# A change to a kernel

A Trainium2 kernel in Tile. Each change is traced through the code before it is run; then its result is given, and at the end why.

## The inputs

From the reference program:

~~~python
D_MODEL = 1024
BATCH = 1
SEQ = 512
DEPTH = 1
GDN_HEADS = 4
GDN_HEAD_DIM = 128
GDN_WIDTH = GDN_HEADS * GDN_HEAD_DIM
GDN_CONV = 4
GDN_CHUNK = 64
DIL_HEADS = 8
DIL_HEAD_DIM = 64
DIL_WIDTH = DIL_HEADS * DIL_HEAD_DIM
DIL_PATTERNS = ((128, 1), (512, 4), (2048, 16))
BAND_BLOCK = 128
MIX_WIDTH = GDN_WIDTH + DIL_WIDTH
IN_COLS = 3 * GDN_WIDTH + GDN_WIDTH + 2 * GDN_HEADS + 3 * DIL_WIDTH
D_FF = 2816
FFN_CONV = 3
EPS = 1e-6
DEPTH_2 = 2
GRID_W = 64
CTX_LEN = 256
EXPAND = 2
D_INNER = EXPAND * D_MODEL
HG_HEAD_DIM = 128
HG_HEADS = D_INNER // HG_HEAD_DIM
HG_STREAMS = 5
FT_GROUPS = 8
FT_GROUP_DIM = D_INNER // FT_GROUPS
CHUNK = 64
N_MIXERS = 2
N_HGRN = (DEPTH_2 + 1) // 2
N_FOURIER = DEPTH_2 // 2
_drawn_inputs = setup_inputs
def setup_inputs(seed=0):
    out = dict(first_inputs(seed))
    for name, value in second_inputs(seed + 1).items():
        if name != "x":
            out[name + "_2"] = value
    return out
def setup_inputs(seed=0):
    import zlib
    import numpy as np
    out = dict(_drawn_inputs(seed))
    spreads = {}
    factors = {'norm1_w': 3.5,
     'gdn_norm_w': 6.387,
     'norm2_w': 4.152,
     'final_norm_w': 2.822,
     'ctx_2': 8.0,
     'c_ctx_2': 8.0,
     'ada_b_2': 5.586,
     'norm_g_2': 3.419,
     'hg_lb_logits_2': 6.839,
     'hg_norm_g_2': 6.336}
    for name, (base, spread) in spreads.items():
        noise = np.random.default_rng([zlib.crc32(name.encode()), seed]).standard_normal(out[name].shape)
        drawn = base * np.exp(spread * noise) if base else spread * noise
        out[name] = __import__('jax').numpy.asarray(drawn.astype(out[name].dtype))
    for name, factor in factors.items():
        out[name] = (out[name] * factor).astype(out[name].dtype)
    return out
~~~

## The kernel

This version passes the check below. Parts that the changes do not touch are left out, as marked.

~~~python
from contextlib import ExitStack
import concourse.bass as bass
import concourse.tile as tile
from concourse import mybir
from concourse._compat import with_exitstack
F32 = mybir.dt.float32
F32R = mybir.dt.float32r
I32 = mybir.dt.int32
U32 = mybir.dt.uint32
AF = mybir.ActivationFunctionType
ALU = mybir.AluOpType
PSUM = bass.MemoryType.PSUM
P = 128
T = 512
TB = 4
D = 1024
KD = 8
TC = 256
EPS = 1e-6
FF_GROUPS = (5, 5, 4, 4, 4)
N_FF = 22
VEC = {}
# ... lines 23 to 30 left out
VEC_N = _off
CST_N = 1440
OUT_SHAPE = (512, 1024)
def sub_ap(t, off, dims):
    return bass.AP(t.tensor, t.offset + off, [list(t.ap[0])] + [list(d) for d in dims])
@with_exitstack
def hybrid_kernel(ctx: ExitStack, tc: tile.TileContext, A: dict, out: bass.AP, dbg=None):
    nc = tc.nc
    act, dve, pool, pe = nc.scalar, nc.vector, nc.gpsimd, nc.tensor
    const = ctx.enter_context(tc.tile_pool(name="const", bufs=1))
    acts = ctx.enter_context(tc.tile_pool(name="acts", bufs=1))
    sm = ctx.enter_context(tc.tile_pool(name="sm", bufs=4))
    wk = ctx.enter_context(tc.tile_pool(name="wk", bufs=2))
    psp = ctx.enter_context(tc.tile_pool(name="psp", bufs=2, space=PSUM))
    pst = ctx.enter_context(tc.tile_pool(name="pst", bufs=2, space=PSUM))
    drp = ctx.enter_context(tc.tile_pool(name="drp", bufs=1, space=bass.MemoryType.DRAM))
    std = [drp.tile([P, 256], F32, name=f"std{h}") for h in range(16)]
    bg = ExitStack()
    adp = bg.enter_context(tc.tile_pool(name="adp", bufs=1, side="right"))
    def dump(name, ap):
        if dbg is not None and name in dbg:
            nc.sync.dma_start(dbg[name], ap)
    call = const.tile([P, CST_N + VEC_N + 512], F32, name="call")
    cst = call[:, 0:CST_N]
    vec = call[:, CST_N:CST_N + VEC_N]
    aux = call[:, CST_N + VEC_N:]
    nc.sync.dma_start(vec, A["vec"])
    def V(name, i=0, n=1):
        o, w = VEC[name]
        return vec[:, o + i:o + i + n]
    ident = cst[:, 0:128]
    ones = cst[:, 128:256]
    triu = cst[:, 256:384]
    def lmask(l):
        return cst[:, 384 + 128 * l:512 + 128 * l]
    def cmask(l):
        return cst[:, 1280 + 32 * l:1312 + 32 * l]
    def pt():
        return pst.tile([P, T], F32, name="pt", tag="pt")
    def v4(ap):
        return ap.rearrange("p (a b) -> p a b", a=TB)
    def b4(ap):
        return ap.unsqueeze(1).broadcast_to([P, TB, ap.shape[-1]])
    def col4(ap):
        return ap.unsqueeze(2).broadcast_to([P, ap.shape[-1], 128])
    def rsqrt(src, n, scale, eps, name):
        v = sm.tile([P, n], F32, name=name + "_v", tag=f"rs_v{n}")
        y = sm.tile([P, n], F32, name=name + "_y", tag=f"rs_y{n}")
        u = sm.tile([P, n], F32, name=name + "_u", tag=f"rs_u{n}")
        dve.tensor_scalar(v, src, float(scale), float(eps), ALU.mult, ALU.add)
        dve.tensor_scalar(y.bitcast(I32), v.bitcast(I32), 1, None, ALU.logical_shift_right)
        dve.tensor_scalar(y.bitcast(I32), y.bitcast(I32), -1, 0x5F3759DF, ALU.mult, ALU.add)
        for _ in range(3):
            dve.tensor_tensor(u, y, y, ALU.mult)
            dve.scalar_tensor_tensor(u, u, -0.5, v, ALU.mult, ALU.mult)
            dve.scalar_tensor_tensor(y, u, 1.5, y, ALU.add, ALU.mult)
        return y
    def bcast_rows(cols, ps=None):
        dg = wk.tile([P, TB, 128], F32, name="dg", tag="dg")
        dve.tensor_tensor(dg, b4(ident), col4(cols), ALU.mult)
        ps = pt() if ps is None else ps
        pe.matmul(ps, ones, dg.rearrange("p a b -> p (a b)"), start=True, stop=True)
        return ps
    def split(src, hi, lo, bias=None):
        if bias is None:
            act.activation(hi, src, AF.Copy)
            dve.tensor_tensor(lo, src, hi.bitcast(F32), ALU.subtract)
        else:
            act.activation(hi, src, AF.Identity, bias=bias)
            dve.scalar_tensor_tensor(lo, src, bias, hi.bitcast(F32), ALU.add, ALU.subtract)
    wst = {}
    def wload(src, n=1024, pre="w"):
        wp, nb = wst["pool"], wst["bufs"] if pre == "w" else 2
        w = []
        for i in range(0, n, 512):
            m = min(512, n - i)
            raw = wp.tile([P, m], F32, name="wraw", tag=pre + "raw", bufs=nb)
            nc.sync.dma_start(raw, src[:, i:i + m])
            hi = wp.tile([P, m], F32R, name="whi", tag=pre + "hi", bufs=nb)
            lo = wp.tile([P, m], F32R, name="wlo", tag=pre + "lo", bufs=nb)
            act.activation(hi, raw, AF.Copy)
            pool.tensor_tensor(lo, raw, hi.bitcast(F32), ALU.subtract)
            w.append((hi, lo))
        return w
    def wk_(w, k):
        s = slice((k % 4) * 128, (k % 4 + 1) * 128)
        return w[k // 4][0][:, s], w[k // 4][1][:, s]
    def mm3(ps, whi, wlo, hhi, hlo, first, last):
        pe.matmul(ps, whi, hhi, start=first, stop=False)
        pe.matmul(ps, whi, hlo, start=False, stop=False)
        pe.matmul(ps, wlo, hhi, start=False, stop=last)
    def proj(w, hhi, hlo, nk=KD, n=T, tag="pp"):
        ps = psp.tile([P, T], F32, name=tag, tag="pp")
        for k in range(nk):
            mm3(ps[:, 0:n], *wk_(w, k), hhi[k], hlo[k], k == 0, k == nk - 1)
        return ps
    def norm_cols(xs):
        acc = [wk.tile([P, T], F32, name=f"nacc{j}", tag="cv") for j in range(2)]
        for k in range(KD):
# ... lines 130 to 132 left out
            else:
                sq = wk.tile([P, T], F32, name="nsq", tag="nsq")
                act.activation(sq, xs[k], AF.Square)
                (dve if k % 2 else pool).tensor_tensor(a, a, sq, ALU.add)
        ps = pt()
# ... lines 138 to 141 left out
    def norm2_rows(xs, wcol):
        acc = wk.tile([P, T], F32, name="nacc", tag="cv")
        acw = wk.tile([P, T], F32, name="nacw", tag="cv")
        act.activation(acc, xs[0], AF.Square)
        act.activation(acw, xs[0], AF.Square, scale=wcol(0))
        for k in range(1, KD):
            sq = wk.tile([P, T], F32, name="nsq", tag="nsq")
            act.activation(sq, xs[k], AF.Square)
            dve.tensor_tensor(acc, acc, sq, ALU.add)
            sw = wk.tile([P, T], F32, name="nsw", tag="th")
            act.activation(sw, xs[k], AF.Square, scale=wcol(k))
            pool.tensor_tensor(acw, acw, sw, ALU.add)
        ps = pt()
# ... lines 155 to 158 left out
        m2 = sm.tile([P, TB], F32, name="m2", tag="qsc")
# ... lines 160 to 165 left out
    def norm_split(xs, wcol, hhi, hlo, shcol=None):
        rb = bcast_rows(norm_cols(xs))
        for k in range(KD):
            h = wk.tile([P, T], F32, name="nh", tag="nsq")
            dve.scalar_tensor_tensor(h, xs[k], wcol(k), rb, ALU.mult, ALU.mult)
            split(h, hhi[k], hlo[k], None if shcol is None else shcol(k))
    def act_pair(nk=KD, n=T, nm="h"):
        return [[acts.tile([P, n], F32R, name=f"{nm}{c}{k}", tag=f"a{c}{k}", bufs=1) for k in range(nk)] for c in ("hi", "lo")]
# ... lines 174 to 176 left out
    wst.update(pool=b1.enter_context(tc.tile_pool(name="wpa", bufs=2)), bufs=4)
    yp = b1.enter_context(tc.tile_pool(name="yp", bufs=1))
    ap_ = b1.enter_context(tc.tile_pool(name="ap", bufs=1))
    gp = b1.enter_context(tc.tile_pool(name="gp", bufs=1))
    x0 = [yp.tile([P, T], F32, name=f"x0_{k}", tag=f"y{k}") for k in range(KD)]
    bar = gp.tile([P, 64], F32, name="bar")
# ... lines 183 to 187 left out
    atab = ap_.tile([P, T], F32, name="atab")
# ... lines 189 to 193 left out
    r1b = gp.tile([P, T], F32, name="r1b")
    act.activation(r1b, bcast_rows(norm_cols(x0)), AF.Copy)
    y32 = [yp.tile([P, T], F32, name=f"y{k}", tag=f"y{k}") for k in range(KD)]
    bahi = gp.tile([P, 64], F32R, name="bahi")
    balo = gp.tile([P, 64], F32R, name="balo")
# ... lines 199 to 202 left out
    ba = gp.tile([P, T], F32, name="ba", tag="kn", bufs=2)[0:8]
# ... lines 204 to 207 left out
    gates = gp.tile([P, TB, 8], F32, name="gates")
    dve.tensor_copy(gates, pg[:, 0:32].rearrange("p (a b) -> p a b", a=TB))
    def gt(name):
        return gp.tile([P, TB, 4], F32, name=name)
# ... lines 212 to 233 left out
    ea = gp.tile([P, 4], F32, name="ea")
# ... lines 235 to 242 left out
    def v16(ap):
        return ap.rearrange("p (a b) -> p a b", a=TB)
# ... lines 245 to 255 left out
    def conv_silu(ps, ci, dst):
        w = lambda i: hvec[:, ci * 4 + i:ci * 4 + i + 1]
        x = wk.tile([P, T], F32, name="cx", tag="nsq")
        dve.tensor_tensor(x, ps, r1b, ALU.mult)
        cv = wk.tile([P, T], F32, name="cv", tag="cv")
        act.activation(cv, x, AF.Copy, scale=w(3))
        for s in (1, 2, 3):
            dve.scalar_tensor_tensor(cv[:, s:], x[:, 0:T - s], w(3 - s), cv[:, s:], ALU.mult, ALU.add)
        th = wk.tile([P, T], F32, name="th", tag="th")
        act.activation(th, cv, AF.Tanh)
        dve.scalar_tensor_tensor(dst, th, 1.0, cv, ALU.add, ALU.mult)
    def silu2(ps, dst):
        th = wk.tile([P, T], F32, name="th", tag="th")
        act.activation(th, ps, AF.Tanh, scale=0.5)
        dve.scalar_tensor_tensor(dst, th, 1.0, ps, ALU.add, ALU.mult)
    def g512(name, tag, bufs=1):
        return gp.tile([P, T], F32, name=name, tag=tag, bufs=bufs)
    def pp():
        return psp.tile([P, T], F32, name="pp", tag="pp")
    def gdn_in(h):
# ... lines 276 to 279 left out
        tg = wk.tile([P, TB, 128], F32, name="tg", tag="dg")
# ... lines 281 to 283 left out
        E = g512("E", "E")
# ... lines 285 to 287 left out
        act.activation(E, E, AF.Exp)
        qd = g512("qd", "qd", 2)
        act.activation(qd, gr, AF.Exp)
        for b in range(TB):
            s = slice(b * 128, (b + 1) * 128)
            dve.scalar_tensor_tensor(E[:, s], E[:, s], beta[:, b, h:h + 1], triu, ALU.mult, ALU.mult)
        pstat = pp()
        for j, s in enumerate((q, k)):
            sq = wk.tile([P, T], F32, name="nsq", tag="nsq")
            act.activation(sq, s, AF.Square)
            for b in range(TB):
                pe.matmul(pstat[:, j * 4 + b:j * 4 + b + 1], sq[:, b * 128:(b + 1) * 128], ones[:, 0:1], start=True, stop=True)
        rs = rsqrt(pstat[:, 0:8], 8, 1.0, EPS, "l2")
        qsc = sm.tile([P, TB], F32, name="qsc", tag="qsc")
        dve.tensor_scalar(qsc, rs[:, 0:4], 128.0 ** -0.5, None, ALU.mult)
        rkb = bcast_rows(rs[:, 4:8], pp())
        kn = g512("kn", "kn", 2)
        dve.tensor_tensor(kn, k, rkb, ALU.mult)
        pkk = pp()
        for b in range(TB):
            s = slice(b * 128, (b + 1) * 128)
            pe.matmul(pkk[:, s], kn[:, s], kn[:, s], start=True, stop=True)
        LT = g512("LT", "LT", 2)
        dve.tensor_tensor(LT, pkk, E, ALU.mult)
        pqk = pp()
        for b in range(TB):
            s = slice(b * 128, (b + 1) * 128)
            pe.matmul(pqk[:, s], kn[:, s], q[:, s], start=True, stop=True)
        at = g512("at", "at", 2)
        dve.tensor_tensor(at, pqk, E, ALU.mult)
        dve.tensor_tensor(qd, qd, q, ALU.mult)
        v = g512("gv", "gv", 2)
        conv_silu(proj(wload(A["w_in"][8 + h]), hhi, hlo), 8 + h, v)
        zs = g512("zs", "zs", 2)
        dve.tensor_tensor(zs, proj(wload(A["w_in"][12 + h]), hhi, hlo), r1b, ALU.mult)
        silu2(zs, zs)
        return kn, v, qd, at, LT, zs, qsc
    def ptp(h):
        return pt() if h % 2 == 0 else ps1.tile([P, T], F32, name="pt1", tag="pt1")
    def gdn_rec(h, kn, v, qd, at, LT, zs, qsc):
        pkt = ptp(h)
        for b in range(TB):
            s = slice(b * 128, (b + 1) * 128)
            pe.transpose(pkt[:, s], kn[:, s], ident)
        kg = g512("kg", f"kg{h % 2}")
        ke = g512("ke", f"ke{h % 2}")
        for b in range(TB):
            s = slice(b * 128, (b + 1) * 128)
            act.activation(kg[:, s], pkt[:, s], AF.Copy, scale=gam[:, b, h:h + 1])
            act.activation(ke[:, s], pkt[:, s], AF.Copy, scale=kec[:, b, h:h + 1])
        pvt = ptp(h)
        for b in range(TB):
            s = slice(b * 128, (b + 1) * 128)
            pe.transpose(pvt[:, s], v[:, s], ident)
        vt = g512("vt", f"vt{h % 2}")
        act.activation(vt, pvt, AF.Copy)
        M = g512("M", f"M{h % 2}")
        N = g512("N", f"N{h % 2}")
        l0 = gp.tile([P, T], F32, name="lt", tag=f"lt{h % 2}", bufs=2)
        dve.tensor_tensor(v4(l0), v4(LT), b4(lmask(0)), ALU.mult)
        dve.tensor_tensor(v4(M), b4(ident), v4(l0), ALU.subtract)
        pn = ptp(h)
        for b in range(TB):
            s = slice(b * 128, (b + 1) * 128)
            pe.transpose(pn[:, s], M[:, s], ident)
        act.activation(N, pn, AF.Copy)
        for l in range(1, 7):
            lt = gp.tile([P, T], F32, name="lt", tag=f"lt{h % 2}", bufs=2)
            pool.tensor_tensor(v4(lt), v4(LT), b4(lmask(l)), ALU.mult)
            pa = ptp(h)
            for b in range(TB):
                s = slice(b * 128, (b + 1) * 128)
                pe.matmul(pa[:, s], lt[:, s], N[:, s], start=True, stop=True)
            a = g512("Aa", f"Aa{h % 2}")
            act.activation(a, pa, AF.Copy)
            if l < 6:
                pn = ptp(h)
                for b in range(TB):
                    s = slice(b * 128, (b + 1) * 128)
                    pe.matmul(pn[:, s], M[:, s], a[:, s], start=True, stop=True)
                dve.tensor_tensor(N, N, pn, ALU.subtract)
            pm = ptp(h)
            for b in range(TB):
                s = slice(b * 128, (b + 1) * 128)
                pe.matmul(pm[:, s], a[:, s], M[:, s], start=True, stop=True)
            dve.tensor_tensor(M, M, pm, ALU.subtract)
        puv = ptp(h)
        for b in range(TB):
            s = slice(b * 128, (b + 1) * 128)
            pe.matmul(puv[:, s], M[:, s], vt[:, s], start=True, stop=True)
        uv = g512("uv", f"N{h % 2}")
        act.activation(uv, puv, AF.Copy)
        pwk = ptp(h)
        for b in range(TB):
            s = slice(b * 128, (b + 1) * 128)
            pe.matmul(pwk[:, s], kg[:, s], M[:, s], start=True, stop=True)
        wkT = g512("wkT", f"Aa{h % 2}")
        act.activation(wkT, pwk, AF.Copy)
        o = g512("o", f"kg{h % 2}")
        oss = sm.tile([P, TB], F32, name="oss", tag="oss")
        S = None
        for b in range(TB):
            s = slice(b * 128, (b + 1) * 128)
            if b:
                pw = ptp(h)
                pe.matmul(pw[:, 0:128], wkT[:, s], S, start=True, stop=True)
                dve.tensor_tensor(uv[:, s], uv[:, s], pw[:, 0:128], ALU.subtract)
            po = ptp(h)
            pe.matmul(po[:, 0:128], at[:, s], uv[:, s], start=True, stop=b == 0)
            if b:
                pe.matmul(po[:, 0:128], qd[:, s], S, start=False, stop=True)
            if b < TB - 1:
                pS = ptp(h)
                pe.matmul(pS[:, 0:128], ke[:, s], uv[:, s], start=True, stop=True)
                Sn = gp.tile([P, 128], F32, name="S", tag=f"S{h % 2}", bufs=3)
                if b == 0:
                    dve.tensor_copy(Sn, pS[:, 0:128])
                else:
                    dve.scalar_tensor_tensor(Sn, S, gend[:, b, h:h + 1], pS[:, 0:128], ALU.mult, ALU.add)
                S = Sn
            act.activation(o[:, s], po[:, 0:128], AF.Copy, scale=qsc[:, b:b + 1])
            osq = wk.tile([P, 128], F32, name="osq", tag="osq", bufs=1)
            dve.tensor_tensor_reduce(osq, o[:, s], o[:, s], 1.0, 0.0, ALU.mult, ALU.add, oss[:, b:b + 1])
        ro = rsqrt(oss, TB, 1.0 / 128, EPS, "or")
        pot = ptp(h)
        for b in range(TB):
            s = slice(b * 128, (b + 1) * 128)
            act.activation(o[:, s], o[:, s], AF.Copy, scale=ro[:, b:b + 1])
            pe.transpose(pot[:, s], o[:, s], ident)
        dve.scalar_tensor_tensor(y32[h], pot, hvec[:, 180:181], zs, ALU.mult, ALU.mult)
    ps1 = b1.enter_context(tc.tile_pool(name="ps1", bufs=2, space=PSUM))
    psa = b1.enter_context(tc.tile_pool(name="psa", bufs=2, space=PSUM))
    def pa():
        return psa.tile([P, T], F32, name="pa", tag="pa")
    def attn_score(q, k, i, e):
        r = slice(64 * e, 64 * e + 64)
        n = 128 * (i + 1)
        c0 = 384 - 128 * i
        ps = pa()
        pe.matmul(ps[:, 0:n], q[r, i * 128:n], k[r, 0:n], start=True, stop=True)
        pr = ap_.tile([P, T], F32, name="pr", tag="pr", bufs=2)
        mx = sm.tile([P, 1], F32, name="mx", tag="mx")
        dve.tensor_tensor_reduce(pr[:, 0:n], ps[:, 0:n], atab[:, c0:512], -0.125, 3.0e38, ALU.add, ALU.min, mx)
        den = sm.tile([P, 1], F32, name="den", tag="den")
        act.activation(pr[:, 0:n], pr[:, 0:n], AF.Exp, scale=-1.0, bias=mx, accum_out=den)
        dve.reciprocal(den, den)
        dg = ap_.tile([P, 128], F32, name="adg", tag="adg", bufs=2)
        dve.tensor_scalar(dg, ident, den, None, ALU.mult)
        return pr, dg
    def attn_trans(pr, dg, i):
        n = 128 * (i + 1)
        pT = pa()
        for j in range(i + 1):
            pe.matmul(pT[:, j * 128:(j + 1) * 128], pr[:, j * 128:(j + 1) * 128], dg, start=True, stop=True)
        PT = ap_.tile([P, T], F32, name="PT", tag="PT", bufs=2)
        act.activation(PT[:, 0:n], pT[:, 0:n], AF.Copy)
        return PT
    def attn_pv(p, vt, PT, i, e):
        r = slice(64 * e, 64 * e + 64)
        po = pa()
        for j in range(i + 1):
            pe.matmul(po[r, 0:128], vt[:, j * 128 + 64 * e:j * 128 + 64 * e + 64], PT[:, j * 128:(j + 1) * 128], start=j == 0, stop=j == i)
        act.activation(y32[4 + p][r, i * 128:(i + 1) * 128], po[r, 0:128], AF.Copy)
    def attn_pair(p):
        q = ap_.tile([P, T], F32, name="aq", tag="aq")
        k = ap_.tile([P, T], F32, name="ak", tag="ak")
        v = ap_.tile([P, T], F32, name="av", tag="pr", bufs=2)
        for d, ci in ((q, 16 + p), (k, 20 + p), (v, 24 + p)):
            ps = pa()
            pmm(wload(A["w_in"][ci], pre="a"), hhi, hlo, ps)
            dve.tensor_tensor(d, ps, r1b, ALU.mult)
        pv = pa()
        for b in range(TB):
            s = slice(b * 128, (b + 1) * 128)
            pe.transpose(pv[:, s], v[:, s], ident)
        vt = ap_.tile([P, T], F32, name="avt", tag="avt")
        act.activation(vt, pv, AF.Copy)
        units = [(i, e) for i in range(TB) for e in range(2)]
        sc, tr = {}, {}
        for u in range(len(units) + 2):
            if u < len(units):
                sc[u] = attn_score(q, k, *units[u])
            if 1 <= u <= len(units):
                tr[u - 1] = attn_trans(*sc[u - 1], units[u - 1][0])
            if u >= 2:
                attn_pv(p, vt, tr[u - 2], *units[u - 2])
# ... lines 474 to 476 left out
    def bpt():
        return cps.tile([P, T], F32, name="cpt", tag="cpt")
    def lbc(j, d, h):
        return lbt[:, j, d * 16 + h:d * 16 + h + 1]
    def silu_ev(ps, dst):
        th = wk.tile([P, T], F32, name="th", tag="th")
        act.activation(th, ps, AF.Tanh, scale=0.5)
        act.activation(dst, ps, AF.Copy)
        dve.scalar_tensor_tensor(dst, th, 1.0, dst, ALU.add, ALU.mult)
    def gate_f(ps, th, d, h, f, k):
        act.activation(th, ps, AF.Tanh, scale=0.5)
        act.activation(f, th, AF.Identity, scale=lbc(4, d, h), bias=lbc(3, d, h))
        act.activation(k, th, AF.Identity, scale=lbc(5, d, h), bias=lbc(4, d, h))
    def adaln_init():
        sc = adp.tile([P, 8, 32], F32, name="sc")
        th = adp.tile([P, 16], F32, name="adth")
        act.activation(th, V("c", 0, 16), AF.Tanh, scale=0.5)
        dve.scalar_tensor_tensor(th, th, 1.0, V("c", 0, 16), ALU.add, ALU.mult)
        dve.memset(sc, 0.0)
        for m in range(2):
            dve.tensor_scalar(sc[:, :, m], th[:, m * 8:m * 8 + 8], 0.5, None, ALU.mult)
        l0, l1 = V("lbl", 0, 32), V("lbl", 32, 32)
        dve.tensor_tensor(lbt[:, 0], l0, l1, ALU.max)
        dve.tensor_tensor(lbt[:, 1], l0, lbt[:, 0], ALU.subtract)
        dve.tensor_tensor(lbt[:, 2], l1, lbt[:, 0], ALU.subtract)
        act.activation(lbt[:, 1:3], lbt[:, 1:3], AF.Exp)
        dve.tensor_tensor(lbt[:, 2], lbt[:, 1], lbt[:, 2], ALU.add)
        dve.reciprocal(lbt[:, 2], lbt[:, 2])
# ... lines 505 to 507 left out
        dve.tensor_scalar(lbt[:, 5], lbt[:, 0], 0.5, -0.5, ALU.mult, ALU.add)
        return sc
    def adaln_round(sc, r, psum):
        ps = psum()
        for k in range(KD):
            for i in range(2):
                w = adp.tile([P, T], F32, name="araw", tag="araw", bufs=3)
                nc.sync.dma_start(w, A["ada_w"][r, k][:, i * T:(i + 1) * T])
                for j in range(2):
                    g = 2 * i + j
                    pe.matmul(ps[32 * g:32 * g + 32, 0:256], sc[:, k], w[:, j * 256:(j + 1) * 256], start=k == 0, stop=k == KD - 1)
        row = adp.tile([P, 256], F32, name="adrow", tag="adrow")
        act.activation(row, ps[:, 0:256], AF.Copy)
        ptr = psum()
        for j in range(2):
            pe.transpose(ptr[:, j * 128:(j + 1) * 128], row[:, j * 128:(j + 1) * 128], ident)
        for m in range(2):
            dve.tensor_tensor(
# ... lines 526 to 528 left out
    def adaln_vec():
        sc = adq.tile([P, D], F32, name="scb")
        nc.sync.dma_start(sc, A["cvec"].broadcast_to([P, D]))
        for i in range(0, D, T):
            th = wk.tile([P, T], F32, name="th", tag="th")
            s = sc[:, i:i + T]
            act.activation(th, s, AF.Tanh, scale=0.5)
            dve.scalar_tensor_tensor(s, th, 1.0, s, ALU.add, ALU.mult)
        return sc
    def adaln_cols(sc, cols):
        for c in cols:
            acc = aux[:, 498 + c % 4:499 + c % 4]
            for i in range(2):
                w = adp.tile([P, T], F32, name="araw", tag="araw", bufs=3)
                nc.sync.dma_start(w, A["ada_v"][c - 16][:, i * T:(i + 1) * T])
                dve.tensor_tensor_reduce(w, w, sc[:, i * T:(i + 1) * T], 0.5, acc if i else V("adab", c), ALU.mult, ALU.add, mod[:, c, 0:1] if i else acc)
    def make_gsc(j, ng, ci, m):
        dve.scalar_tensor_tensor(gsc[:, j], mod[:, ci:ci + 8, m], 1.0, V(ng, 0, 8), ALU.add, ALU.mult)
    def cwload(src):
        w = []
        for j in range(2):
            raw = cfp.tile([P, T], F32, name="craw", tag="craw", bufs=3)
            nc.sync.dma_start(raw, src[:, j * T:(j + 1) * T])
            hi = cfp.tile([P, T], F32R, name="chi_", tag="cwhi", bufs=3)
            lo = cfp.tile([P, T], F32R, name="clo_", tag="cwlo", bufs=3)
            act.activation(hi, raw, AF.Copy)
            pool.tensor_tensor(lo, raw, hi.bitcast(F32), ALU.subtract)
            w.append((hi, lo))
        return w
    def pmm(w, hi, lo, ps):
        for k in range(KD):
            mm3(ps, *wk_(w, k), hi[k], lo[k], k == 0, k == KD - 1)
    def ctx_norm():
        chi, clo = [[cfp.tile([P, TC], F32R, name=f"c{c}{k}") for k in range(KD)] for c in ("hi", "lo")]
        acc = cfp.tile([P, TC], F32, name="cacc", tag="cth")
        def cload(k):
            x = cfp.tile([P, 2, TC], F32, name="cx", tag="cX", bufs=2)[:, 0]
            nc.sync.dma_start(x, A["ctx"][k])
            return x
        act.activation(acc, cload(0), AF.Square)
        for k in range(1, KD):
            sq = cfp.tile([P, TC], F32, name="csq", tag="csq")
            act.activation(sq, cload(k), AF.Square)
            dve.tensor_tensor(acc, acc, sq, ALU.add)
        ps = bpt()
# ... lines 574 to 576 left out
        dg = cfp.tile([P, 2, 128], F32, name="cdg", tag="csq")
# ... lines 578 to 580 left out
        for k in range(KD):
            h = cfp.tile([P, TC], F32, name="cnh", tag="csq")
# ... lines 583 to 585 left out
    def ctx_head(h, chi, clo):
        X = cfp.tile([P, 2, TC], F32, name="cX", tag="cX", bufs=2)
        F = cfp.tile([P, 2, TC], F32, name="cF", tag="cF", bufs=2)
        ps = cps.tile([P, T], F32, name="cpp", tag="cpp")
        for d in range(2):
            pd = ps[:, d * TC:(d + 1) * TC]
            pmm(cwload(A["hg_w"][16 * (1 + d) + h]), chi, clo, pd)
            gate_f(pd, cfp.tile([P, TC], F32, name="cth", tag="cth"), d, h, F[:, d], X[:, d])
        psv = cps.tile([P, T], F32, name="cpp", tag="cpp")
        pmm(cwload(A["hg_w"][48 + h]), chi, clo, psv[:, 0:TC])
        v = cfp.tile([P, TC], F32, name="cv", tag="cv")
        act.activation(v, psv[:, 0:TC], AF.Copy)
        cur, L = F, TC
        for l in range(8):
# ... lines 600 to 604 left out
            if l < 7:
                nx = cfp.tile([P, 2, L // 2], F32, name="cT", tag=f"cT{l}")
# ... lines 607 to 612 left out
        vT = cfp.tile([P, TC], F32, name="cvT", tag="cvT")
# ... lines 614 to 618 left out
        kT = cfp.tile([P, T], F32, name="ckT", tag="ckT")
# ... lines 620 to 624 left out
        so = cfp.tile([P, 256], F32, name="so", tag="cv")
# ... lines 626 to 646 left out
    wst.update(pool=ctx.enter_context(tc.tile_pool(name="wpb", bufs=2)), bufs=5)
    xp = ctx.enter_context(tc.tile_pool(name="xp", bufs=1, reuse_waits="tile"))
    xs = [xp.tile([P, T], F32, name=f"x{k}", tag=f"x{k}") for k in range(KD)]
    for k in range(KD):
        nc.sync.dma_start(xs[k], A["x"][k])
    cfp = bg.enter_context(tc.tile_pool(name="cfp", bufs=1, side="right"))
    cps = bg.enter_context(tc.tile_pool(name="cps", bufs=2, space=PSUM, side="right"))
    chi, clo = ctx_norm()
    adq = bg.enter_context(tc.tile_pool(name="adq", bufs=1, side="right"))
    scb = adaln_vec()
    for c in range(KD):
        ps = proj(wload(A["w_out"][c]), yhi, ylo)
# ... lines 659 to 663 left out
    with tc.tile_pool(name="fp", bufs=2, reuse_waits="tile") as fp:
        def fconv(ps, ci, half):
            cv = wk.tile([P, T], F32, name="cv", tag="cv")
            w = (lambda i: hvec[:, 48 + ci * 3 + i:49 + ci * 3 + i]) if half else (lambda i: V("fconv", ci * 3 + i))
            act.activation(cv, ps, AF.Copy, scale=w(2))
            for s in (1, 2):
                dve.scalar_tensor_tensor(cv[:, s:], ps[:, 0:T - s], w(2 - s), cv[:, s:], ALU.mult, ALU.add)
            return cv
        f0 = 0
        for gi, gn in enumerate(FF_GROUPS):
            uhi, ulo = [[fp.tile([P, T], F32R, name=f"u{c}{j}", tag=f"u{c}{j}") for j in range(gn)] for c in ("hi", "lo")]
            for j in range(gn):
                f = f0 + j
                g = fconv(proj(wload(A["w_up"][f]), hhi, hlo), f, True)
                th = wk.tile([P, T], F32, name="th", tag="th")
# ... lines 679 to 698 left out
    for k in range(KD):
        h = wk.tile([P, T], F32, name="nh", tag="nsq")
        dve.scalar_tensor_tensor(h, xs[k], fg0[:, k:k + 1], rb2, ALU.mult, ALU.mult)
        split(h, hhi[k], hlo[k], mod[:, k, 0:1])
    r1s = wk.tile([P, T], F32, name="r1s", tag="cv")
# ... lines 704 to 710 left out
    psx = ctx.enter_context(tc.tile_pool(name="psx", bufs=2, space=PSUM, reuse_waits="tile"))
    psy = ctx.enter_context(tc.tile_pool(name="psy", bufs=1, space=PSUM, side="right", reuse_waits="tile"))
    def px():
        return psx.tile([P, T], F32, name="px", tag="px")
    def py():
        return psy.tile([P, T], F32, name="py", tag="py")
    def pz():
        return psy.tile([P, T], F32, name="pz", tag="pz")
    hp = b2.enter_context(tc.tile_pool(name="hp", bufs=2, reuse_waits="tile"))
    def hgrn_a(h):
        X = hp.tile([P, 4, T], F32, name="X", tag="X", bufs=3)
        F = hp.tile([P, 2, T], F32, name="F", tag="F")
        q = hp.tile([P, T], F32, name="hq", tag="hq")
        st = hp.tile([P, 2, 128], F32, name="st", tag="st", bufs=3)
        nc.sync.dma_start(st.rearrange("p a b -> p (a b)"), std[h])
        silu_ev(proj(wload(A["hg_w"][h]), hhi, hlo), q)
        for d in range(2):
            ps = proj(wload(A["hg_w"][16 * (1 + d) + h]), hhi, hlo)
            gate_f(ps, wk.tile([P, T], F32, name="th", tag="th"), d, h, F[:, d], X[:, 3 * d])
        kd = hp.tile([P, T], F32, name="kd", tag="kd")
# ... lines 731 to 734 left out
    def hgrn_vz(h):
        v = hp.tile([P, T], F32, name="hv", tag="hv")
        act.activation(v, proj(wload(A["hg_w"][48 + h]), hhi, hlo), AF.Copy)
        zs = hp.tile([P, T], F32, name="hz", tag="hz")
        silu_ev(proj(wload(A["hg_w"][64 + h]), hhi, hlo), zs)
        pv = pz()
        for b in range(TB):
            pe.transpose(pv[:, b * 128:(b + 1) * 128], v[:, b * 128:(b + 1) * 128], ident)
        vt = hp.tile([P, T], F32, name="hvt", tag="hvt")
        act.activation(vt, pv, AF.Copy)
        return vt, zs
    def hgrn_b(X, F, q, kd):
        S = hp.tile([P, T], F32, name="S", tag="S")
        Sc = hp.tile([P, 128], F32, name="Sc", tag="Sc", bufs=1)
        def blocks(ps, a, b_, w, x):
            for b in range(TB):
                for r in range(0, 128, w):
                    i, j = b * 128 + r, b * 128 + (r ^ x)
                    pe.matmul(ps[r:r + w, b * w:(b + 1) * w], a[:, i:i + w], b_[:, j:j + w], start=True, stop=True)
        def place(src, w, x):
            for r in range(0, 128, w):
                c = r ^ x
                act.activation(v4(S)[r:r + w, :, c:c + w], src[r:r + w, 0:TB * w].rearrange("p (a b) -> p a b", a=TB), AF.Copy)
# ... lines 758 to 761 left out
        for l in range(7):
            m = 1 << l
            ps = px()
            kc = hp.tile([P, T], F32, name="kc", tag="kc")
            act.activation(kc.rearrange("p (n a m) -> p n a m", a=2, m=m), sub_ap(X, 0, [[2 * m, T // (2 * m)], [3 * T + m, 2], [1, m]]), AF.Copy)
            qc = hp.tile([P, T], F32, name="qc", tag="qc")
# ... lines 768 to 785 left out
            nx = hp.tile([P, 2, L // 2], F32, name="hT", tag=f"hT{l}", bufs=1)
# ... lines 787 to 790 left out
    def hgrn_c(h, X, st, S, cur, vt, zs):
        yh = hp.tile([P, T], F32R, name="hyh", tag="hyh", bufs=6)
        yl = hp.tile([P, T], F32R, name="hyl", tag="hyl", bufs=6)
        kT = []
        for d in range(2):
# ... lines 796 to 799 left out
            t_ = hp.tile([P, T], F32, name="hkT", tag="hkT")
# ... lines 801 to 804 left out
        for d in range(2):
# ... lines 806 to 811 left out
            for j, b in enumerate(order):
                states[d, b] = cs
                if j < TB - 1:
                    ns = hp.tile([P, 128], F32, name="hS", tag="hS", bufs=6)
                    dve.scalar_tensor_tensor(ns, cs, cur[:, d, b:b + 1], pS[:, b * 128:(b + 1) * 128], ALU.mult, ALU.add)
                    cs = ns
        po = py()
        sq = wk.tile([P, T], F32, name="nsq", tag="nsq")
        oss = sm.tile([P, TB], F32, name="oss", tag="oss")
# ... lines 821 to 836 left out
    def hgrn_out(h0, n):
        for c in range(KD):
            w = wload(A["hg_wo"][c][:, h0 * 128:(h0 + n) * 128], n * 128)
            ps = psp.tile([P, T], F32, name="pd", tag="pp")
            for i in range(n):
                mm3(ps, *wk_(w, i), *ys[h0 + i], i == 0, i == n - 1)
            dve.scalar_tensor_tensor(xs[c], ps, mod[:, 16 + c, 0:1], xs[c], ALU.mult, ALU.add)
# ... lines 844 to 848 left out
        S, cur = hgrn_b(X, F, q, kd)
# ... lines 850 to 858 left out
    with tc.tile_pool(name="tp", bufs=2) as tp, tc.tile_pool(name="tcp", bufs=1) as tcp:
        fd = [tcp.tile([P, 2, 3, 128], F32R, name=f"fd{i}") for i in range(2)]
        cs = [[tcp.tile([P, T], F32R, name=f"cs{i}{b}") for b in range(TB)] for i in range(2)]
        fhi, flo = [[tcp.tile([P, T], F32R, name=f"f{c}{k}") for k in range(KD)] for c in ("hi", "lo")]
        def load_split(hi, lo, src):
            n = src.shape[-1]
            raw = tp.tile([P, T], F32, name="dftraw", tag="fy", bufs=4)[:, 0:n]
            nc.sync.dma_start(raw, src)
            split(raw, hi, lo)
# ... lines 868 to 871 left out
        def tok_major(k, col, half, dst):
            xw = wk.tile([P, T], F32, name="xw", tag="th")
            act.activation(xw, xs[k], AF.Copy, scale=col)
            for b in range(TB):
                pe.transpose(half[b][:, (k % 4) * 128:(k % 4 + 1) * 128], xw[:, b * 128:(b + 1) * 128], ident)
                if k % 4 == 3:
                    if b % 2:
                        dve.tensor_copy(dst[b], half[b])
                    else:
                        act.activation(dst[b], half[b], AF.Copy)
        def halves():
            return [py(), pz(), px(), px()]
        def xt_tiles():
            return [[tp.tile([P, T], F32, name=f"xt{b}", tag=t, bufs=4) for b in range(TB)] for t in ("fy", "fz")]
# ... lines 886 to 892 left out
        shs = sm.tile([P, KD], F32, name="shs", tag="rs_v8")
        dve.tensor_scalar(shs, mod[:, 24:32, 0], 2.0 ** 0.5, None, ALU.mult)
        hT = []
        for f in range(2):
            for b in range(TB):
                i = f * TB + b
                th_ = tp.tile([P, T], F32R, name="hTh", tag="uh" if i < 3 else "tyh", bufs=3 if i < 3 else 5)
                tl_ = tp.tile([P, T], F32R, name="hTl", tag="ul" if i < 3 else "tyl", bufs=3 if i < 3 else 5)
# ... lines 901 to 911 left out
        for k in range(KD):
            h = wk.tile([P, T], F32, name="nh", tag="nsq")
            dve.scalar_tensor_tensor(h, xs[k], gsc[:, 2, k:k + 1], rb, ALU.mult, ALU.mult)
            split(h, hhi[k], hlo[k], mod[:, 24 + k, 0:1])
        def ft_z(g):
            zs = []
            for j in range(2):
                z = tp.tile([P, T], F32, name="fz", tag="fz", bufs=4)
                silu2(proj(wload(A["ft_w"][16 + 2 * g + j]), hhi, hlo), z)
                zs.append(z)
            return zs
        def ft_u(g):
            us = []
            for j in range(2):
                ps = proj(wload(A["ft_w"][2 * g + j]), fhi, flo)
                uh = tp.tile([P, T], F32R, name="uh", tag="uh", bufs=3)
                ul = tp.tile([P, T], F32R, name="ul", tag="ul", bufs=3)
# ... lines 929 to 936 left out
            for ps, fwd, rev in ((pA, ALU.subtract, ALU.add), (pB, ALU.add, ALU.subtract)):
                y = tp.tile([P, T], F32, name="fy", tag="fy", bufs=4)
# ... lines 939 to 943 left out
        def ft_y(g, ys, zs):
            r = []
            for j in range(2):
                y = ys[j]
                dump(f"fy{2 * g + j}", y)
                dve.scalar_tensor_tensor(y, zs[j], 0.5, y, ALU.mult, ALU.mult)
                yh = tp.tile([P, T], F32R, name="tyh", tag="tyh", bufs=5)
                yl = tp.tile([P, T], F32R, name="tyl", tag="tyl", bufs=5)
                split(y, yh, yl)
                r.append((yh, yl))
            return r
        def ft_out(t0, yl_):
            n = len(yl_)
            for c in range(KD):
                w = wload(A["ft_wo"][c][:, t0 * 128:(t0 + n) * 128], n * 128)
                ps = psp.tile([P, T], F32, name="pd", tag="pp")
                for i in range(n):
                    mm3(ps, *wk_(w, i), *yl_[i], i == 0, i == n - 1)
                dve.scalar_tensor_tensor(xs[c], ps, mod[:, 40 + c, 0:1], xs[c], ALU.mult, ALU.add)
# ... lines 963 to 980 left out
        for b in range(TB):
            for f in range(2):
                if f:
                    dve.tensor_scalar(xt[f][b], xt[f][b], rs[:, b:b + 1], None, ALU.mult)
                else:
                    act.activation(xt[f][b], xt[f][b], AF.Copy, scale=rs[:, b:b + 1])
                nc.sync.dma_start(out[b * 128:(b + 1) * 128, f * T:(f + 1) * T], xt[f][b])
def _layout(inputs):
    import numpy as np
    def g(n):
        return np.asarray(inputs[n])
    def ctile(w):
        k, c = w.shape
        return np.ascontiguousarray(w.reshape(k // 128, 128, c // 128, 128).transpose(2, 1, 0, 3).reshape(c // 128, 128, k))
    def cols(v):
        return v.reshape(-1, 128).T
    A = {}
# ... lines 998 to 1010 left out
    A["hg_wo"] = ctile(g("hg_w_out_2")[0])
    r1 = np.concatenate([np.arange(1, 128), [0]])
    r2 = np.concatenate([256 - np.arange(1, 128), [128]])
    perm = np.concatenate([np.concatenate([q * 256 + r1, q * 256 + r2]) for q in range(8)])
    fw = g("ft_w_in_2")[0]
# ... lines 1016 to 1019 left out
    parts = {
# ... lines 1021 to 1024 left out
        "c": cols(g("c_2")[0]), "cctx": cols(g("c_ctx_2")), "adab": cols(g("ada_b_2").reshape(-1)),
        "alog": np.broadcast_to(g("a_log")[0], (128, 4)), "dtb": np.broadcast_to(g("dt_bias")[0], (128, 4)),
    }
    A["vec"] = np.ascontiguousarray(np.concatenate([parts[n] for n in VEC], axis=1))
    i = np.arange(128)
    cst = np.zeros((128, CST_N), np.float32)
    cst[:, 0:128] = np.eye(128)
    cst[:, 128:256] = 1.0
    cst[:, 256:384] = i[:, None] <= i[None, :]
    xo = i[:, None] ^ i[None, :]
    for l in range(7):
        cst[:, 384 + 128 * l:512 + 128 * l] = (xo >> l) == 1
    for l in range(5):
        cst[:, 1280 + 32 * l:1312 + 32 * l] = ((i[:, None] % 32) ^ np.arange(32)[None, :]) >> l == 1
    dl = i[:, None] + 384 - np.arange(512)[None, :]
    mult = ((dl >= 0) & (dl <= 128)).astype(np.float32)
    mult += (dl >= 0) & (dl % 4 == 0)
    mult += (dl >= 0) & (dl % 16 == 0)
    A["cst"] = cst
    A["atab"] = np.where(mult > 0, 8.0 * np.log(np.maximum(mult, 1.0)), -1e30).astype(np.float32)
    s = 1.0 / np.sqrt(512.0 * 256.0)
    kk = np.concatenate([np.arange(1, 128), [0]])
    kn = np.concatenate([np.arange(1, 128), [128]])
    cc = np.arange(256)[:, None]
    w = lambda f, k: f(2 * np.pi * ((cc * k) % 256) / 256)
    fd = np.stack([w(np.cos, kk), w(np.sin, kk), w(np.cos, kn)], axis=1)
    fd = fd.reshape(2, 128, 3 * 128)
    A["dft_d"] = np.ascontiguousarray(fd.transpose(1, 0, 2).reshape(128, 768).astype(np.float32))
    n = np.arange(512)[:, None]
    ft = np.concatenate([np.cos(2 * np.pi * ((n * np.arange(257)) % 512) / 512), np.sin(2 * np.pi * ((n * np.arange(1, 256)) % 512) / 512)], axis=1)
    A["dft_n"] = np.ascontiguousarray((s * ft).reshape(4, 128, 512).transpose(1, 0, 2).reshape(128, 2048).astype(np.float32))
    return A
def kernel(**inputs):
# ... lines 1058 to 1063 left out
    A = {n: nc.dram_tensor("in_" + n, a.shape, mybir.dt.from_np(a.dtype), kind="ExternalInput").ap() for n, a in arrays.items()}
    out = nc.dram_tensor("out_0", OUT_SHAPE, F32, kind="ExternalOutput").ap()
    with _tile.TileContext(nc, schedule_with_timeline_sim=True) as tc:
        hybrid_kernel(tc, A, out)
    r = _run(nc, [{"in_" + n: a for n, a in arrays.items()}], core_ids=[0])
# ... lines 1069 to 1071 left out
~~~

## The check

Each version is built for the chip and then run in the instruction-level simulator with its race detector on. The run must end, and the outputs must be finite and agree with the reference within bounds. A version can fail by a data race, a semaphore race, a deadlock, NaN or inf, wrong values, a read of memory that it has not written, or a refusal by the build. The simulator fills memory that was never written with NaN and refuses most reads of bytes that still belong to an earlier tile. Tile gives a tile its slot at its first write; tiles of one tag take their slots in the order in which the code first writes them, while other ready work may be reordered; a deadlock over slots is found when the kernel is built.

## Change 1, to the kernel above

~~~diff
--- before.py
+++ after.py
@@ -399,7 +399,7 @@
             if b < TB - 1:
                 pS = ptp(h)
                 pe.matmul(pS[:, 0:128], ke[:, s], uv[:, s], start=True, stop=True)
-                Sn = gp.tile([P, 128], F32, name="S", tag=f"S{h % 2}", bufs=3)
+                Sn = gp.tile([P, 128], F32, name="S", tag=f"S{h % 2}", bufs=2)
                 if b == 0:
                     dve.tensor_copy(Sn, pS[:, 0:128])
                 else:
@@ -419,39 +419,48 @@
     psa = b1.enter_context(tc.tile_pool(name="psa", bufs=2, space=PSUM))
     def pa():
         return psa.tile([P, T], F32, name="pa", tag="pa")
-    def attn_score(q, k, i, e):
-        r = slice(64 * e, 64 * e + 64)
+    def attn_score(q, k, i):
         n = 128 * (i + 1)
         c0 = 384 - 128 * i
-        ps = pa()
-        pe.matmul(ps[:, 0:n], q[r, i * 128:n], k[r, 0:n], start=True, stop=True)
-        pr = ap_.tile([P, T], F32, name="pr", tag="pr", bufs=2)
-        mx = sm.tile([P, 1], F32, name="mx", tag="mx")
-        dve.tensor_tensor_reduce(pr[:, 0:n], ps[:, 0:n], atab[:, c0:512], -0.125, 3.0e38, ALU.add, ALU.min, mx)
-        den = sm.tile([P, 1], F32, name="den", tag="den")
-        act.activation(pr[:, 0:n], pr[:, 0:n], AF.Exp, scale=-1.0, bias=mx, accum_out=den)
+        ps = [pa() for e in range(2)]
+        for e in range(2):
+            r = slice(64 * e, 64 * e + 64)
+            pe.matmul(ps[e][:, 0:n], q[r, i * 128:n], k[r, 0:n], start=True, stop=True)
+        den = sm.tile([P, 2], F32, name="den", tag="den")
+        pr = []
+        for e in range(2):
+            w = ap_.tile([P, T], F32, name="pr", tag="pr", bufs=3)
+            mx = sm.tile([P, 1], F32, name="mx", tag="mx")
+            dve.tensor_tensor_reduce(w[:, 0:n], ps[e][:, 0:n], atab[:, c0:512], -0.125, 3.0e38, ALU.add, ALU.min, mx)
+            act.activation(w[:, 0:n], w[:, 0:n], AF.Exp, scale=-1.0, bias=mx, accum_out=den[:, e:e + 1])
+            pr.append(w)
         dve.reciprocal(den, den)
-        dg = ap_.tile([P, 128], F32, name="adg", tag="adg", bufs=2)
-        dve.tensor_scalar(dg, ident, den, None, ALU.mult)
-        return pr, dg
-    def attn_trans(pr, dg, i):
+        return pr, den
+    def attn_trans(pr, i):
         n = 128 * (i + 1)
-        pT = pa()
-        for j in range(i + 1):
-            pe.matmul(pT[:, j * 128:(j + 1) * 128], pr[:, j * 128:(j + 1) * 128], dg, start=True, stop=True)
-        PT = ap_.tile([P, T], F32, name="PT", tag="PT", bufs=2)
-        act.activation(PT[:, 0:n], pT[:, 0:n], AF.Copy)
+        PT = []
+        for e in range(2):
+            pT = pa()
+            for j in range(i + 1):
+                s = slice(j * 128, (j + 1) * 128)
+                pe.transpose(pT[:, s], pr[e][:, s], ident)
+            w = ap_.tile([P, T], F32, name="PT", tag="PT", bufs=2)
+            act.activation(w[:, 0:n], pT[:, 0:n], AF.Copy)
+            PT.append(w)
         return PT
-    def attn_pv(p, vt, PT, i, e):
-        r = slice(64 * e, 64 * e + 64)
+    def attn_pv(vt, PT, den, i, ot):
         po = pa()
-        for j in range(i + 1):
-            pe.matmul(po[r, 0:128], vt[:, j * 128 + 64 * e:j * 128 + 64 * e + 64], PT[:, j * 128:(j + 1) * 128], start=j == 0, stop=j == i)
-        act.activation(y32[4 + p][r, i * 128:(i + 1) * 128], po[r, 0:128], AF.Copy)
+        for e in range(2):
+            for j in range(i + 1):
+                pe.matmul(po[:, 64 * e:64 * e + 64], PT[e][:, j * 128:(j + 1) * 128], vt[:, j * 128 + 64 * e:j * 128 + 64 * e + 64], start=j == 0, stop=j == i)
+        dve.tensor_tensor(
+            ot[:, i * 128:(i + 1) * 128].rearrange("p (a b) -> p a b", a=2),
+            po[:, 0:128].rearrange("p (a b) -> p a b", a=2),
+            den.unsqueeze(2).broadcast_to([P, 2, 64]), ALU.mult)
     def attn_pair(p):
-        q = ap_.tile([P, T], F32, name="aq", tag="aq")
+        q = ap_.tile([P, T], F32, name="aq", tag="aq", bufs=2)
         k = ap_.tile([P, T], F32, name="ak", tag="ak")
-        v = ap_.tile([P, T], F32, name="av", tag="pr", bufs=2)
+        v = ap_.tile([P, T], F32, name="av", tag="pr", bufs=3)
         for d, ci in ((q, 16 + p), (k, 20 + p), (v, 24 + p)):
             ps = pa()
             pmm(wload(A["w_in"][ci], pre="a"), hhi, hlo, ps)
@@ -462,15 +471,20 @@
             pe.transpose(pv[:, s], v[:, s], ident)
         vt = ap_.tile([P, T], F32, name="avt", tag="avt")
         act.activation(vt, pv, AF.Copy)
-        units = [(i, e) for i in range(TB) for e in range(2)]
+        ot = ap_.tile([P, T], F32, name="aot", tag="aq", bufs=2)
         sc, tr = {}, {}
-        for u in range(len(units) + 2):
-            if u < len(units):
-                sc[u] = attn_score(q, k, *units[u])
-            if 1 <= u <= len(units):
-                tr[u - 1] = attn_trans(*sc[u - 1], units[u - 1][0])
-            if u >= 2:
-                attn_pv(p, vt, tr[u - 2], *units[u - 2])
+        for i in range(TB + 2):
+            if i < TB:
+                sc[i] = attn_score(q, k, i)
+            if 1 <= i <= TB:
+                tr[i - 1] = attn_trans(sc[i - 1][0], i - 1)
+            if i >= 2:
+                attn_pv(vt, tr[i - 2], sc[i - 2][1], i - 2, ot)
+        po = pa()
+        for b in range(TB):
+            s = slice(b * 128, (b + 1) * 128)
+            pe.transpose(po[:, s], ot[:, s], ident)
+        act.activation(y32[4 + p], po, AF.Copy)
     mod = aux[:, 184:280].rearrange("p (a b) -> p a b", b=2)
     gsc = aux[:, 280:304].rearrange("p (a b) -> p a b", b=8)
     lbt = aux[:, 304:496].rearrange("p (a b) -> p a b", b=32)
~~~

### Trace

1. The hunks, in order.
 - `gdn_rec`: tag `S{h % 2}` goes from 3 slots to 2, [128,128] F32, 512 bytes a slot.
 - `attn_score`: handles both halves `e`. It takes two `pa` tiles, two `pr` tiles (tag now 3 slots), a `den` of [128,2] and two `mx`; `adg` is removed.
 - `attn_trans`: two `pa` tiles filled by plain transposes, copied into two `PT` tiles; tag `PT` stays at 2 slots.
 - `attn_pv`: one `po` from tag `pa`, laid out query by dim, scaled by `den` into `ot`.
 - `attn_pair`: `aq` has 2 slots (`q`, `ot`), `av` shares `pr` with 3. The loop runs i = 0..5, with a last transpose into `y32[4 + p]`.

2. Tag `S` with 2 slots. b=0 writes S0. At b=1, `pw` and `po` read S0, and `scalar_tensor_tensor(Sn, S, ...)` reads S0 while writing S1 into the second slot. At b=2, `pw` and `po` read S1, and S2 takes S0's slot; S0's last reader was the b=1 update, which made S1 itself. b=3 makes no state and reads S2. At most two are live, so this hunk closes. Head h+2 starts its S0 after S1's readers, all earlier in the code.

3. Arithmetic of the new attention. The score matmul takes q rows `64*e..64*e+63`, K=64, and gives query by key in `ps[e]`, up to 512 columns, one bank. The Exp pass leaves unnormalised weights, with sums in `den[:, e:e + 1]`. `pe.transpose` gives key by query. In `attn_pv`, lhsT = PT (key by query) and rhs = `vt` (key by dim) give query by dim in `po[:, 64e:64e+64]`. The scale per query is then `den` on the partition. `ot` is query by dim, and the last transpose gives dim by query, with e=0 on rows 0..63 and e=1 on rows 64..127, the layout that the old row slices wrote. Values agree on paper.

4. PSUM bits in `po`. Group e=0 runs j=0..i and closes before e=1's `start=True`. The Trainium skill's PSUM page says that a first matmul clears bits over the whole bank and not data, so the finished columns 0..63 stay. The two groups never interleave in the code, and both are on one in-order engine for matmuls. Closed.

5. Operands. `dve.tensor_tensor` reads one PSUM tensor and `den` from SBUF, writes SBUF in F32. The views are [128,2,64] on all three. `den` is written in both columns before `reciprocal`, and `ot` in all four column blocks before the last transposes. Legal and fully written.

6. `sm` tags: `mx` makes 2 per step over 4 slots, each used only by its own Exp. `den` makes 1 per step; den(i) is last read in `attn_pv` two steps later, so 3 are live against the pool's 4. Closed. Space: `pr` and `aq` each grow 2048 bytes, `adg` gives back 1024 and the two `S` tags 1024, so about +2 KiB; the total cannot be formed from the printed lines.

7. Can `pr` with 3 slots stall? Per step two are made. The sequence is v, pr(0,0), pr(0,1), pr(1,0), pr(1,1). pr(1,0) takes v's slot, free once v is transposed. pr(1,1) needs pr(0,0)'s slot, freed by the transposes of `attn_trans` for unit 0, which come later in the code and need a `pa` slot. The `pa` order there is ps(1,0), ps(1,1), pT(0,0), pT(0,1). ps(1,0) is released once the reduce into pr(1,0) is done, so pT(0,0) gets that bank, the transposes run, pr(0,0) frees, and pr(1,1) can be written. At i=2, pr(2,0) takes pr(0,1)'s slot; pr(2,1) needs pr(1,0), freed by filling pT(1,0), which takes ps(2,0)'s bank. The tag works only because other work may be reordered, but it does work.

8. Does `PT` with 2 slots hold the doubled tiles? At i=1, `attn_trans` writes PT(0,0) and PT(0,1): both slots are held. Their only readers are the matmuls of `attn_pv` for unit 0, called at i=2, after `attn_trans` for unit 1:
 `tr[i - 1] = attn_trans(sc[i - 1][0], i - 1)`
 `attn_pv(vt, tr[i - 2], sc[i - 2][1], i - 2, ot)`
 So PT(1,0) cannot be written until `attn_pv` of unit 0 has read PT(0,0). As in step 7, this alone might be rescued by reordering, so the banks that `attn_pv` needs decide it.

9. Tag `pa` at i=2, 2 slots, first writes in code order: ps(2,0), ps(2,1), pT(1,0), pT(1,1), po(0).
 - ps(2,0) is released by the reduce into pr(2,0); pT(1,0) takes its bank.
 - The transposes into pT(1,0) free pr(1,0); pr(2,1) is written; ps(2,1) is released; pT(1,1) takes its bank.
 - Both banks now hold pT(1,0) and pT(1,1).
 - pT(1,0) is released by `act.activation(w[:, 0:n], pT[:, 0:n], AF.Copy)`, whose target PT(1,0) needs PT(0,0)'s slot.
 - pT(1,1) is released by the copy into PT(1,1), which needs PT(0,1)'s slot.
 - PT(0,0) and PT(0,1) are released by matmuls that write po(0).
 - po(0) needs a bank of `pa`, held by pT(1,0) and pT(1,1).
 The cycle is closed: copy, PT slot, `attn_pv` matmul, `pa` bank, copy.

10. Could po(0) be first written before pT(1,1) and break the cycle? Tiles of one tag are first written in code order, and po(0) follows both pT tiles of unit 1. Could po(0) use another pool? `attn_pv` says `po = pa()`, and `psa` has `bufs=2`. Could earlier banks be spare? By that point every earlier `pa` tile (projections, `pv`, ps(0), pT(0), ps(1)) is already past, and only two slots exist. No order escapes.

11. The old code as a count check: one PT per unit, with `attn_trans` of u-1 before `attn_pv` of u-2. PT(u-1) and PT(u-2) fill the two slots, PT(u-3) being already consumed. In the new loop, PT(1,0), PT(1,1), PT(0,0), PT(0,1) would have to coexist in two slots, given how `po` queues behind both pT tiles. The doubled count is exactly the difference.

12. Remaining place: `aq` with 2 slots. q, then `ot`, then the next pair's q in the old q's slot, then the next `ot` once the last transposes have read the former. No stall. The final `po = pa()` would also be fine if reached.

13. Weighing: values, operand rules, `S`, `den` and `pr` hold. The cycle between tags `PT` and `pa` in the first attention pair, at i=2, is independent of timing and is met while the scheduler allocates slots at build. The forecast is a deadlock reported by the build, before any simulated value exists.

Verdict before the run: it deadlocks (chance of passing: 3 in 100).

### Result

The version deadlocked.

~~~text
DeadlockException: Deadlock detected!
Tile araw_4778 (needed by I-4779, InstDMACopy from kernel.py::557) is waiting for a slot of tag 'araw' (without tag= or offset=, a tile's tag is its name) of pool 'adp' (bufs=3); all of that tag's slots are held by araw_4769, araw_4772, araw_4775.
Tile hhi0_3480 (needed by I-3496, InstActivation from kernel.py::96) is waiting for a slot of tag 'ahi0' of pool 'acts' (bufs=1); all of that tag's slots are held by hhi0_142.
Tile whi_2747 (needed by I-2749, InstActivation from kernel.py::111) is waiting for a slot of tag 'ahi' of pool 'wpa' (bufs=2); all of that tag's slots are held by whi_2709, whi_2715.
Tile wraw_2783 (needed by I-2784, InstDMACopy from kernel.py::108) is waiting for a slot of tag 'araw' of pool 'wpa' (bufs=2); all of that tag's slots are held by wraw_2745, wraw_2751.
Tile hhi1_3481 (needed by I-3498, InstActivation from kernel.py::96) is waiting for a slot of tag 'ahi1' of pool 'acts' (bufs=1); all of that tag's slots are held by hhi1_143.
Tile pa_2629 (needed by I-2630, InstMatmult from kernel.py::455) is waiting for a slot of tag 'pa' (without tag= or offset=, a tile's tag is its name) of pool 'psa' (bufs=2); all of that tag's slots are held by pa_2619, pa_2624.
Tile PT_2622 (needed by I-2623, InstActivation from kernel.py::448) is waiting for a slot of tag 'PT' (without tag= or offset=, a tile's tag is its name) of pool 'ap' (bufs=2); all of that tag's slots are held by PT_2599, PT_2603.
Tile hhi2_3482 (needed by I-3500, InstActivation from kernel.py::96) is waiting for a slot of tag 'ahi2' of pool 'acts' (bufs=1); all of that tag's slots are held by hhi2_144.
Tile hhi3_3483 (needed by I-3502, InstActivation from kernel.py::96) is waiting for a slot of tag 'ahi3' of pool 'acts' (bufs=1); all of that tag's slots are held by hhi3_145.
If the tiles on a line above must be live at the same time, raise bufs= for their tag or give some of them another tag.
[cut]
~~~

## Trying a fix

Step 9 found it: po(0) is `pa_2629`, waiting behind `pa_2619` and `pa_2624`; PT(1,0) is `PT_2622`, waiting for `PT_2599` or `PT_2603`. A repair must let po(0) precede unit 1's transposes; swapping the two loop calls does so without more memory.

~~~diff
--- before.py
+++ after.py
@@ -477,8 +477,8 @@
             if i < TB:
                 sc[i] = attn_score(q, k, i)
+            if i >= 2:
+                attn_pv(vt, tr[i - 2], sc[i - 2][1], i - 2, ot)
             if 1 <= i <= TB:
                 tr[i - 1] = attn_trans(sc[i - 1][0], i - 1)
-            if i >= 2:
-                attn_pv(vt, tr[i - 2], sc[i - 2][1], i - 2, ot)
         po = pa()
         for b in range(TB):
~~~

At i=2 the reduce into pr(2,0) releases ps(2,0), and po(0) takes that bank. Its matmuls free both `PT` slots, and the scaling into `ot` releases the bank to pT(1,0), which frees pr(1,0) for pr(2,1). Later steps repeat this order, and `den` still has three live tiles in four slots. The patch adds no memory; the remaining risk is a fault that the deadlock hid. Chance of passing: 88 in 100.

The patched version passed the check.

The run confirms that the swap cures the fault and that the rest of change 1 passes with it, in the simulator, not on a chip. Nothing of the change is given up; unit 1's transposes can no longer take their `pa` banks ahead of po(0). "A repair must let po(0) precede unit 1's transposes" is false: a third `PT` slot would also break the cycle. No other printed place needs mending.

## Why change 1 failed

The deciding rule is stated under "The check": tiles of one tag are first written in code order, so the `po` that would free the `PT` slots cannot pass `pa` tiles written earlier in the code. Before the change one `PT` and one `pT` per unit protected the same call order: one `pT` could not hold both banks, and the reduce released the bank of `ps` to `po`.

On a chip. The build stops while the instructions are being ordered, so no program exists and nothing reaches a chip.

The trace in hindsight. The forecast was right, and step 9 decided it. Step 11 is false in "PT(1,0), PT(1,1), PT(0,0), PT(0,1) would have to coexist": three suffice, since PT(1,0) in a third slot would release pT(1,0)'s bank to po(0). The deadlock left the values and the later trips open. The patched version differs only in the order of two calls, so its pass bears out the rest together: the values of steps 3 to 5, the two-slot `S` of step 2, `den` and the space total that step 6 left open, and `aq` of step 12. It also shows that three `pr` slots suffice to the end in the patched order; the build took step 7's own order only up to i=2.

To carry over. When a change to a pipelined loop makes more tiles of a tag per step, or leaves a tag fewer slots, list the first writes of each tag in code order. Check whether the consumer that frees one tag needs a slot of another that is queued behind the producer's tiles. If it does, and the producer's tiles can fill the slots of that other tag, check that enough of those tiles can be released without that consumer for it to get a slot; in the old loop one `pT` could not fill the two banks.
